# A change to a kernel

A Trainium2 kernel in raw Bass. Each change is traced through the code before it is run; then its result is given, and at the end why.

## The inputs

From the reference program:

~~~python
D_MODEL = 1024
BATCH = 1
SEQ = 512
DEPTH = 2
HEAD_DIM = 64
ROPE_DIM = HEAD_DIM // 4
ROPE_THETA = 500000.0
NORM_EPS = 1e-6
Q_BLOCK = 128
D_FF = 4 * D_MODEL
A_HEADS = 8
A_NOPE = HEAD_DIM - ROPE_DIM
A_KV_RANK = 256
IDX_HEADS = 8
IDX_DIM = 64
TOPK_MAX = 256
B_HEADS = 8
C_HEADS = 16
C_KV_GROUPS = 2
C_HPG = C_HEADS // C_KV_GROUPS
CMP_LEN = 32
CMP_STRIDE = 16
CMP_HIDDEN = 2 * HEAD_DIM
SEL_LEN = 64
SEL_N_MAX = 16
WINDOW = 512
N_BRANCH = 3
FORCE_SCORE = 1e4
AB_WIDTHS = (A_HEADS * HEAD_DIM, A_KV_RANK, ROPE_DIM, IDX_HEADS * IDX_DIM, IDX_DIM, IDX_HEADS,
             B_HEADS * HEAD_DIM, B_HEADS * HEAD_DIM, B_HEADS * HEAD_DIM, B_HEADS)
AB_IN = sum(AB_WIDTHS)
C_WIDTHS = (C_HEADS * HEAD_DIM,) + (C_KV_GROUPS * HEAD_DIM,) * 6 + (C_HEADS * N_BRANCH,)
C_IN = sum(C_WIDTHS)
MIX_WIDTH_AB = (A_HEADS + B_HEADS) * HEAD_DIM
MIX_WIDTH_C = C_HEADS * HEAD_DIM
N_EVEN = (DEPTH + 1) // 2
N_ODD = DEPTH // 2
DEPTH_2 = 1
CHUNK = 64
DA_HEADS = 4
DA_HEAD_DIM = 64
def setup_inputs(seed=0):
    out = dict(first_inputs(seed))
    for name, value in second_inputs(seed + 1).items():
        if name != "x":
            out[name + "_2"] = value
    return out
def setup_inputs(seed=0):
    import zlib
    import numpy as np
    out = dict(_drawn_inputs(seed))
    spreads = {}
    factors = {'a_kv_norm': 5.487,
     'a_kidx_norm': 2.954,
     'c_pe_k': 25.96,
     'c_pe_v': 5.017,
     'qn_g_2': 8.0,
     'kn_g_2': 5.425,
     'lam_q1_2': 5.761,
     'lam_k1_2': 5.164,
     'lam_q2_2': 10.753,
     'lam_k2_2': 2.804,
     'subln_g_2': 15.058,
     'sb_out_g_2': 13.511,
     'b_router_g_2': 21.704,
     'b_router_e_2': 23.264,
     'g_ffn_2': 5.74}
    for name, (base, spread) in spreads.items():
        noise = np.random.default_rng([zlib.crc32(name.encode()), seed]).standard_normal(out[name].shape)
        drawn = base * np.exp(spread * noise) if base else spread * noise
        out[name] = __import__('jax').numpy.asarray(drawn.astype(out[name].dtype))
    for name, factor in factors.items():
        out[name] = (out[name] * factor).astype(out[name].dtype)
    return out
~~~

## The kernel

This version passes the check below. Parts that the changes do not touch are left out, as marked.

~~~python
from contextlib import ExitStack
import numpy as np
import concourse.bass as bass
from concourse import mybir
from concourse.alu_op_type import AluOpType as ALU
F32 = mybir.dt.float32
I32 = mybir.dt.int32
U32 = mybir.dt.uint32
ACT = mybir.ActivationFunctionType
AX = mybir.AxisListType
P = 128
T = 512
D = 1024
KT = D // P
NB = T // P
D_FF = 4096
FT = D_FF // P
EPS = 1e-6
NEG = -1e30
TAKEN = -3e38
RING = 8
HD = 64
SCALE = HD ** -0.5
ROPE = 16
TOPK = 128
N_CMP, CMP_LEN, CMP_STRIDE = 31, 32, 16
NE, NG, EPG = 32, 4, 8
EH = 512
CAP = 128
BUCKETS = 32
LV = 640
LAMBDA_INIT = 0.8 - 0.6
N_AB, N_C, N_2, N_O = 24, 16, 24, 8
CH_AB = 0
CH_ABO = CH_AB + N_AB
CH_M0 = CH_ABO + N_O
CH_C = CH_M0 + 2 * FT
CH_CO = CH_C + N_C
CH_M1 = CH_CO + N_O
CH_2 = CH_M1 + 2 * FT
CH_2O = CH_2 + N_2
N_CH = CH_2O + N_O
def shape_constants():
    p = np.arange(P)
    f = np.float32
    c = {}
    c["ident"] = np.eye(P)
    c["ones"] = np.ones((P, P))
    c["pair_ones"] = (p[:, None] // HD == p[None, :] // HD)
# ... lines 50 to 81 left out
    ok = (n[None, None, :] < N_CMP) & (n[None, None, :] * CMP_STRIDE + CMP_LEN - 1 <= t)
    ok = np.repeat(ok[:, :, None, :], 2, axis=2)
    c["cmp_add"] = np.where(ok, 0.0, NEG).reshape(P, -1)
    c["cmp_one"] = ok.reshape(P, -1)
# ... lines 86 to 93 left out
    c["buckets"] = oh
    c["iota"] = np.broadcast_to(np.arange(T), (P, T))
    c["rev8"] = np.broadcast_to(8.0 - np.arange(8), (P, 8))
    c["token"] = np.arange(NB)[None, :] * P + p[:, None]
    c["slot"] = p[:, None]
    return {n: np.ascontiguousarray(a, dtype=f) for n, a in c.items()}
class Packed:
    def __init__(self, parts):
        self.at, w = {}, 0
        for name, a in parts.items():
            self.at[name] = (w, a.shape[1])
            w += a.shape[1]
        self.width = w
        self.array = np.concatenate(list(parts.values()), axis=1)
    def view(self, ap, name):
        o, w = self.at[name]
        return ap[:, o:o + w]
def chunks(w):
    k, n = w.shape
    a = w.reshape(k // D, KT, P, n // P, P)
    return a.transpose(3, 0, 2, 1, 4).reshape(-1, P, KT * P)
def columns(w, cols):
    out = np.zeros((w.shape[0], len(cols)), w.dtype)
    cols = np.asarray(cols)
    out[:, cols >= 0] = w[:, cols[cols >= 0]]
    return out
def lay_out(i):
# ... lines 121 to 153 left out
    a["router"] = tiles(np.concatenate([i["w_router_g_2"][0], i["w_router_e_2"][0]], 1))
    e1 = lambda w: w.reshape(NE, KT, P, EH).transpose(0, 2, 1, 3).reshape(NE, P, KT * EH)
    a["e1"], a["e3"] = e1(i["w1_2"][0]), e1(i["w3_2"][0])
    a["e2"] = i["w2_2"][0].reshape(NE, EH // P, P, D).transpose(0, 2, 1, 3).reshape(NE, P, -1)
    col = lambda v: v.reshape(-1, P).T
    row = lambda v: np.broadcast_to(v.reshape(1, -1), (P, v.size))
# ... lines 160 to 175 left out
class Engine:
    def __init__(self, eng, sem):
        self.eng, self.sem, self.n = eng, sem, 0
    def done(self, ins):
        ins.then_inc(self.sem, 1)
        self.n += 1
        return self.sem, self.n
    def wait(self, *ticks):
        for t in ticks:
            if t is not None:
                self.eng.wait_ge(*t)
class Landing:
    def __init__(self, ap, sem):
        self.ap, self.sem = ap, sem
    def load(self, by, src, *released, dst=None):
        by.wait(*released)
        by.eng.dma_start(self.ap if dst is None else dst, src).then_inc(self.sem, 16)
    def wait(self, reader):
        reader.eng.wait_ge(self.sem, 16)
        reader.eng.sem_clear(self.sem)
class Events(dict):
    def __missing__(self, name):
        return None
class Core:
    def __init__(self):
        self.ev, self.names = Events(), 0
def program(nc, t, cpack, vpack, out, upto=None):
    core = Core()
    core.nc, core.t, core.cpack, core.vpack, core.out = nc, t, cpack, vpack, out
    with ExitStack() as stack:
        core.stack = stack
        begin(core)
        layer_ab(core)
        if upto != "a0":
            mlp(core, CH_M0, "g_m0")
        if upto not in ("a0", "m0"):
            layer_c(core)
        if upto not in ("a0", "m0", "a1"):
            mlp(core, CH_M1, "g_m1")
            norm(core, "g_fin", core.x)
        if upto not in ("a0", "m0", "a1", "fn"):
            layer_2(core)
        if upto is not None:
            dump_x(core)
            return
        moe(core)
def sb(core, name, shape, dt=F32, stack=None):
    core.names += 1
    return (stack or core.stack).enter_context(core.nc.sbuf_tensor(f"{name}_{core.names}", shape, dt)).ap()
def sem(core, name):
    return core.stack.enter_context(core.nc.semaphore(name))
def landing(core, name, shape, stack=None, dt=F32):
    return Landing(sb(core, name, shape, dt, stack), sem(core, "landed_" + name))
def barrier(core):
    for e in core.engines:
        if e.n:
            e.wait((e.sem, e.n))
    core.nc.multi_engine_barrier(list(core.nc.engines), sems_to_clear=core.ticks)
    for e in core.engines:
        e.n = 0
    core.ev.clear()
def loop(core, n):
    barrier(core)
    return core.nc.Fori(0, n)
def const(core, name):
    return core.cpack.view(core.consts, name)
def vec(core, name):
    return core.vpack.view(core.vecs.ap, name)
def begin(core):
    nc, t = core.nc, core.t
    names = ["PE", "ACT", "DVE", "POOL", "SP"]
    sems = [sem(core, "tick_" + n) for n in names]
    assert [s.num for s in sems] == list(range(sems[0].num, sems[0].num + 5))
    core.ticks = range(sems[0].num, sems[0].num + 5)
    engs = [nc.tensor, nc.scalar, nc.vector, nc.gpsimd, nc.sync]
    core.engines = [Engine(e, s) for e, s in zip(engs, sems)]
    core.pe, core.act, core.dve, core.pool, core.sp = core.engines
    core.x = sb(core, "x", [P, KT, T])
    core.u = sb(core, "u", [P, KT, T])
    core.small = sb(core, "small", [P, 512])
    core.rs = sb(core, "rs", [P, T])
    core.sq = [sb(core, f"square{b}", [P, T]) for b in range(2)]
    core.eps = sb(core, "eps", [P, 1])
    core.bank = [core.stack.enter_context(nc.psum_tensor(f"bank{b}", [P, T], F32)).ap() for b in range(8)]
    core.free = [None] * 8
    core.vecs = landing(core, "vecs", [P, core.vpack.width])
    core.cland = landing(core, "consts", [P, core.cpack.width])
    core.consts = core.cland.ap
    core.dense = core.stack.enter_context(ExitStack())
    core.ring = [landing(core, f"ring{s}", [P, KT, P], core.dense) for s in range(RING)]
    xl = Landing(core.x, sem(core, "landed_x"))
    xl.load(core.sp, t["xT"])
    core.cland.load(core.sp, t["consts"])
    core.vecs.load(core.sp, t["vecs"])
    for s in range(RING):
        core.ring[s].load(core.sp, chunk(core, s))
    for e in (core.pe, core.act, core.dve, core.pool):
        for l in (xl, core.cland, core.vecs):
            e.eng.wait_ge(l.sem, 16)
    core.dve.done(core.dve.eng.memset(core.eps, EPS))
    barrier(core)
def chunk(core, at):
    if isinstance(at, int):
        w = core.t["dense"][at:at + 1]
    else:
        w = core.t["dense"][bass.ds(at, 1)]
    return w.rearrange("o p (k m) -> p (o k) m", m=P)
def tile_products(core, slot, rhs, bank, start=True, stop=True, after=()):
    core.pe.wait(core.ev["bank read", bank] if start else None, *after)
    core.ring[slot].wait(core.pe)
    for k in range(KT):
        ins = core.pe.eng.matmul(core.bank[bank], core.ring[slot].ap[:, k, :], rhs(k),
                                 start=start and k == 0, stop=stop and k == KT - 1)
    return core.pe.done(ins)
def refill(core, slot, at, used):
    if at is None:
        return
    core.ring[slot].load(core.sp, chunk(core, at), used)
def evacuate(core, bank, dst, tick, n, after=()):
    e = (core.act, core.dve)[n % 2]
    e.wait(tick, *after)
    if n % 2:
        t = e.done(e.eng.tensor_copy(dst, core.bank[bank]))
    else:
        t = e.done(e.eng.copy(dst, core.bank[bank]))
    core.ev["bank read", bank] = t
    return t
def project(core, first, n, y):
    with loop(core, n // RING) as i:
        for j in range(RING):
            tick = tile_products(core, j, lambda k: core.u[:, k, :], j)
            refill(core, j, i * RING + (first + j + RING), tick)
            evacuate(core, j, y[:, bass.ds(i * RING + j, 1), :].rearrange("p o t -> p (o t)"), tick, j)
        barrier(core)
def add_projection(core, first, ready=()):
    for j in range(N_O):
        tick = tile_products(core, j, lambda k: core.u[:, k, :], j, after=ready)
        nxt = first + j + RING
        refill(core, j, nxt if nxt < N_CH else None, tick)
        core.dve.wait(tick)
        core.ev["bank read", j] = core.dve.done(core.dve.eng.tensor_tensor(
            core.x[:, j, :], core.x[:, j, :], core.bank[j], ALU.add))
    barrier(core)
def sum_squares(core, tiles, weights, bank, after=()):
    for k, src in enumerate(tiles):
        sq = core.sq[k % 2]
        core.act.wait(core.ev["square summed", k % 2], *after)
        t = core.act.done(core.act.eng.activation(sq, src, ACT.Square))
        core.pe.wait(t, core.ev["bank read", bank] if k == 0 else None)
        core.ev["square summed", k % 2] = core.pe.done(core.pe.eng.matmul(
            core.bank[bank], weights, sq, start=k == 0, stop=k == len(tiles) - 1))
    return core.ev["square summed", (len(tiles) - 1) % 2]
def inverse_root(core, dst, src, n, width_tick):
    core.act.wait(width_tick)
    t = core.act.done(core.act.eng.activation(dst, src, ACT.Ln, bias=core.eps[0:dst.shape[0]], scale=1.0 / n))
    core.act.wait(t)
    return t, core.act.done(core.act.eng.activation(dst, dst, ACT.Exp, scale=-0.5))
def norm(core, gain, dst):
    tick = sum_squares(core, [core.x[:, k, :] for k in range(KT)], const(core, "ones"), 7)
    core.ev["bank read", 7], t = inverse_root(core, core.rs, core.bank[7], D, tick)
    core.dve.wait(t)
    for k in range(KT):
        t = core.dve.done(core.dve.eng.scalar_tensor_tensor(
            dst[:, k, :], core.x[:, k, :], vec(core, gain)[:, k:k + 1], core.rs, ALU.mult, ALU.mult))
    barrier(core)
def mlp(core, first, gain):
    norm(core, gain, core.u)
    with ExitStack() as st:
        h = sb(core, "h", [P, FT, T], stack=st)
        r = [sb(core, f"relu{b}", [P, T], stack=st) for b in range(2)]
        with loop(core, FT // RING) as i:
            used = [None, None]
            for j in range(RING):
                tick = tile_products(core, j, lambda k: core.u[:, k, :], j)
                refill(core, j, i * RING + (first + j + RING), tick)
                core.act.wait(tick, used[j % 2])
                t = core.act.done(core.act.eng.activation(r[j % 2], core.bank[j], ACT.Relu))
                core.ev["bank read", j] = t
# ... lines 354 to 369 left out
def rope(core, dst, src, c, s, bank, tmp, ready=()):
    core.pe.wait(core.ev["bank read", bank], *ready)
    t = core.pe.done(core.pe.eng.matmul(core.bank[bank], const(core, "swap"), src, start=True, stop=True))
    core.dve.wait(*ready)
    core.dve.done(core.dve.eng.tensor_tensor(tmp[:, 0:T], src, const(core, c), ALU.mult))
    core.dve.wait(t)
    t = core.ev["bank read", bank] = core.dve.done(core.dve.eng.tensor_tensor(tmp[:, T:], core.bank[bank], const(core, s), ALU.mult))
    core.dve.wait(t)
    return core.dve.done(core.dve.eng.tensor_tensor(dst, tmp[:, 0:T], tmp[:, T:], ALU.add))
def to_tokens(core, dst, tiles, after=()):
    for b in range(NB):
        bank = b % 4
        core.pe.wait(core.ev["bank read", bank], *after)
        for m, src in enumerate(tiles):
            ins = core.pe.eng.transpose(core.bank[bank][:, m * P:(m + 1) * P], src[:, b * P:(b + 1) * P], const(core, "ident"))
# ... lines 385 to 387 left out
        copy = e.eng.tensor_copy if b % 2 else e.eng.copy
# ... lines 389 to 391 left out
def staged(core, units):
    depth = max(len(u) for u in units)
    for step in range(len(units) + depth - 1):
        for s in reversed(range(depth)):
            n = step - s
            if 0 <= n < len(units) and s < len(units[n]):
                units[n][s]()
def soft_buffers(core, st):
    core.E = [sb(core, f"exp{b}", [P, T], stack=st) for b in range(3)]
    core.ET = [sb(core, f"expT{b}", [P, T], stack=st) for b in range(2)]
    core.qs = sb(core, "q_pair", [P, T], stack=st)
    core.ks = sb(core, "k_pair", [P, T], stack=st)
    core.ro = sb(core, "rope_tmp", [P, 2 * T], stack=st)
    core.on = sb(core, "o_tokens", [P, NB, P], stack=st)
def softmax(core, n, b, logits, mask, ready):
# ... lines 407 to 409 left out
    def first():
        core.pe.wait(core.ev["bank read", lb], *ready)
        w = P * (b + 1)
        note["logits"] = core.pe.done(logits(core.bank[lb][:, 0:w], b))
    def second():
        w = P * (b + 1)
        core.dve.wait(note["logits"], core.ev["exp turned", n % 3])
        t = core.ev["bank read", lb] = core.dve.done(core.dve.eng.tensor_tensor_reduce(
            e[:, 0:w], core.bank[lb][:, 0:w], mask(b), -1.0, 3.0e38, ALU.add, ALU.min, neg))
        core.act.wait(t)
        note["exp"] = core.act.done(core.act.eng.activation(
            e[:, 0:w], e[:, 0:w], ACT.Exp, bias=neg, scale=-1.0, accum_out=total))
    note["e"], note["total"] = e, total
    return [first, second], note
def times_values(core, n, b, note, key, values, width, out, finish):
    tb, ob = 3 + n % 2, 5 + n % 2
    eT = core.ET[n % 2]
    def third():
        w = P * (b + 1)
        core.pe.wait(note[key], core.ev["bank read", tb])
        for j in range(b + 1):
            ins = core.pe.eng.transpose(core.bank[tb][:, j * P:(j + 1) * P], note["e"][:, j * P:(j + 1) * P], const(core, "ident"))
        t = core.pe.done(ins)
        core.ev["exp turned", note.get("slot", n % 3)] = t
        en = (core.act, core.dve)[n % 2]
        en.wait(t, core.ev["expT used", n % 2])
        copy = en.eng.tensor_copy if n % 2 else en.eng.copy
        note["eT"] = core.ev["bank read", tb] = en.done(copy(eT[:, 0:w], core.bank[tb][:, 0:w]))
    def fourth():
        core.pe.wait(note["eT"], core.ev["bank read", ob])
        for j in range(b + 1):
            ins = core.pe.eng.matmul(core.bank[ob][:, 0:width], eT[:, j * P:(j + 1) * P], values(j),
                                     start=j == 0, stop=j == b)
        t = core.ev["expT used", n % 2] = core.pe.done(ins)
        finish(core.bank[ob][:, 0:width], t, ob)
    return [third, fourth]
def normalised(core, n, dst, note):
    inv = core.small[:, 128 + n:129 + n]
    def finish(product, tick, ob):
        core.dve.wait(note["exp"])
        t = core.dve.done(core.dve.eng.reciprocal(inv, note["total"]))
        core.dve.wait(t, tick)
        core.ev["heads written"] = core.ev["bank read", ob] = core.dve.done(core.dve.eng.tensor_scalar(dst, product, inv, None, ALU.mult))
    return finish
def store_heads(core, m, ready, bank=7):
    core.pe.wait(core.ev["bank read", bank], *ready)
    for b in range(NB):
        ins = core.pe.eng.transpose(core.bank[bank][:, b * P:(b + 1) * P], core.on[:, b, :], const(core, "ident"))
    t = core.pe.done(ins)
    core.act.wait(t)
    core.ev["bank read", bank] = core.act.done(core.act.eng.copy(
        core.u[:, bass.ds(m, 1), :].rearrange("p o t -> p (o t)"), core.bank[bank]))
def causal(core, b):
    return const(core, "causal")[:, T - P * (b + 1):T]
def pair_products(core, a, q=None, k=None):
    q, k = q if q is not None else core.qs, k if k is not None else core.ks
    r = slice(a * HD, (a + 1) * HD)
    def logits(out, b):
        return core.pe.eng.matmul(out, q[r, b * P:(b + 1) * P], k[r, 0:P * (b + 1)], start=True, stop=True)
    return logits
def layer_ab(core):
    nc, pe, act, dve = core.nc, core.pe, core.act, core.dve
    norm(core, "g_a0", core.u)
    with ExitStack() as st:
        y = sb(core, "y_ab", [P, N_AB, T], stack=st)
        AQ, AQI, BQ, BK, CKV, MI, MF, BV = 0, 4, 8, 12, 16, 18, 19, 20
# ... lines 476 to 485 left out
        add = sb(core, "dsa_mask", [P, 3, T], stack=st)
# ... lines 487 to 561 left out
        for h in range(8):
            for r, src in ((0, a), (32, s)):
                row = HD * (h % 2) + r
                core.sp.eng.dma_start(cum[row:row + 1, h // 2, :], src[h:h + 1]).then_inc(cum_l.sem, 16)
        dve.eng.wait_ge(cum_l.sem, 16 * 16)
        t = dve.done(dve.eng.memset(fl, 0.0))
        t = dve.done(dve.eng.memset(fr, 0.0))
# ... lines 569 to 601 left out
            def products(a):
                main = pair_products(core, a)
                def logits(out, b):
                    r = slice(a * HD, (a + 1) * HD)
                    pe.eng.matmul(out, core.qs[r, b * P:(b + 1) * P], core.ks[r, 0:P * (b + 1)], start=True, stop=False)
                    return pe.eng.matmul(out, fl[r, b * P:(b + 1) * P], fr[r, 0:P * (b + 1)], start=False, stop=True)
                return logits
# ... lines 609 to 611 left out
def pair_attention(core, m, qt, products, mask, values, out=None):
    units, n = [], 0
    for b in range(NB):
        for a in range(2):
            s, note = softmax(core, n, b, products(a), mask, (qt,))
            dst = core.on[:, b, a * HD:(a + 1) * HD]
            val = lambda j, a=a: values[:, j, bass.ds(m * P + a * HD, HD)]
            units.append(s + times_values(core, n, b, note, "exp", val, HD, None, normalised(core, n, dst, note)))
            n += 1
    staged(core, units)
    store_heads(core, m if out is None else out, (core.ev["heads written"],))
def layer_c(core):
    pe, act, dve = core.pe, core.act, core.dve
    norm(core, "g_a1", core.u)
    with ExitStack() as st:
        y = sb(core, "y_c", [P, N_C, T], stack=st)
        KC, KS, KW, VC, VS, VW, GL = 8, 9, 10, 11, 12, 13, 14
# ... lines 629 to 657 left out
        xg = {n: sb(core, f"win_{n}", [P, CMP_LEN, 32], stack=st) for n in "kv"}
# ... lines 659 to 785 left out
    add_projection(core, CH_CO)
def gated(core, n, dst, note, gate, key, after):
    inv = core.small[:, 128 + n:129 + n]
    def finish(product, tick, ob):
        core.dve.wait(note["exp"])
        t = core.dve.done(core.dve.eng.reciprocal(inv, note["total"]))
        core.dve.wait(t, *after)
        t = core.dve.done(core.dve.eng.tensor_tensor(inv, inv, gate, ALU.mult))
        core.dve.wait(t, tick, core.ev["gated", key])
        core.ev["heads written"] = core.ev["bank read", ob] = core.ev["gated", key] = core.dve.done(
            core.dve.eng.scalar_tensor_tensor(dst, product, inv, dst, ALU.mult, ALU.add))
    return finish
def layer_2(core):
    pe, act, dve = core.pe, core.act, core.dve
    norm(core, "g_a2", core.u)
    with ExitStack() as st:
        y = sb(core, "y_2", [P, N_2, T], stack=st)
        DQ, DK, DV, SQ, SK, SV = 0, 4, 8, 12, 16, 20
# ... lines 804 to 812 left out
        scr = core.nc.dram_tensor("bias_scratch", [4, P * LV], F32, kind="Internal").ap()
# ... lines 814 to 826 left out
        for h in range(4):
            src = scr[h, P - 1:P - 1 + P * (LV - 1)].rearrange("(p c) -> p c", c=LV - 1)[:, 0:T]
            core.sp.eng.dma_start(bf.ap[:, h, :], src).then_inc(bf.sem, 16)
        lam = core.small[:, 400:404]
        lt = core.E[0][:, 0:P]
# ... lines 832 to 844 left out
        dve.done(dve.eng.tensor_scalar(gq, vec(core, "g_qn"), SCALE, None, ALU.mult))
        dve.eng.wait_ge(bf.sem, 64)
        t = dve.done(dve.eng.tensor_tensor(bf.ap, bf.ap, const(core, "chunked").unsqueeze(1).to_broadcast([P, 4, T]), ALU.add))
        bm = sb(core, "bias_head", [P, T], stack=st)
# ... lines 849 to 877 left out
        with loop(core, 4) as m:
# ... lines 879 to 882 left out
            for a in range(2):
                r = slice(a * HD, (a + 1) * HD)
                spt, zt, at = {}, {}, {}
                for j in range(3, -1, -1):
# ... lines 887 to 894 left out
                    core.ev["bank read", j] = zt[j] = t
                    dve.wait(t, core.ev["exp turned", j % 2])
                    t = dve.done(dve.eng.scalar_tensor_tensor(e, z, -1.0, z, ALU.mult, ALU.min))
                    act.wait(t)
# ... lines 899 to 903 left out
                for j in range(3, -1, -1):
# ... lines 905 to 916 left out
                    at[j] = act.done(act.eng.activation(zs[j][:, 0:w], zs[j][:, 0:w], ACT.Exp))
                pe.wait(core.ev["bank read", 6], *at.values())
                for b in range(NB):
                    for j in range(b + 1):
                        ins = pe.eng.matmul(core.bank[6][:, b * HD:(b + 1) * HD], zs[j][:, P * (b - j):P * (b - j + 1)],
                                            vb[:, j, bass.ds(m * P + a * HD, HD)], start=j == 0, stop=j == b)
                t = pe.done(ins)
                z_free = [t] * 4
                dve.wait(t)
                core.ev["bank read", 6] = core.ev["heads written"] = dve.done(dve.eng.tensor_copy(
                    core.on[:, :, r], core.bank[6][:, 0:NB * HD].rearrange("p (b d) -> p b d", d=HD)))
            head_norm(core, sq, core.on, 2 * NB, HD, vec(core, "sb_g").unsqueeze(1).to_broadcast([P, 2 * NB, HD]))
            store_heads(core, m + 4, (core.ev["heads written"],))
            barrier(core)
    add_projection(core, CH_2O)
def difference(core, b, n0, n1, note0, note1, lam):
    def stage():
        dve, w = core.dve, P * (b + 1)
        inv = core.small[:, 128 + 2 * b:130 + 2 * b]
# ... lines 936 to 943 left out
        t = dve.done(dve.eng.scalar_tensor_tensor(note0["e"][:, 0:w], note0["e"][:, 0:w], inv[:, 0:1], note1["e"][:, 0:w],
                                                  ALU.mult, ALU.subtract))
        core.ev["exp turned", n1 % 3] = t
        note0["diff"], note0["slot"] = t, n0 % 3
    return stage
def plain(core, b):
    def finish(product, tick, ob):
        core.dve.wait(tick)
        core.ev["heads written"] = core.ev["bank read", ob] = core.dve.done(core.dve.eng.tensor_copy(core.on[:, b, :], product))
    return finish
def head_norm(core, sq, o, n, width, gain):
    act, dve = core.act, core.dve
    st = core.small[:, 320:320 + n]
    ov = o.rearrange("p b d -> p (b d)").rearrange("p (n w) -> p n w", w=width)
    sv = sq.rearrange("p b d -> p (b d)").rearrange("p (n w) -> p n w", w=width)
    act.wait(core.ev["heads written"])
    t = act.done(act.eng.activation(sq, o, ACT.Square))
    dve.wait(t)
# ... lines 962 to 965 left out
    dve.wait(t)
    core.ev["heads written"] = dve.done(dve.eng.tensor_tensor(ov, ov, gain, ALU.mult))
def dump_x(core):
    s = sem(core, "dumped")
    core.sp.eng.dma_start(core.out, core.x).then_inc(s, 16)
    core.sp.eng.wait_ge(s, 16)
def moe(core):
    nc, pe, act, dve, pool, sp = core.nc, core.pe, core.act, core.dve, core.pool, core.sp
    core.dense.close()
    st = core.stack
    half = KT * EH // 2
    core.w = [{(n, h): landing(core, f"{n}_{q}{h}", [P, half], st) for n in ("e1", "e3", "e2") for h in range(2)}
              for q in range(2)]
    for q in range(2):
        for key in core.w[q]:
            load_expert(core, q, key, q)
    norm(core, "g_ffn", core.u)
    core.hscr = nc.dram_tensor("h_tokens", [T, D], F32, kind="Internal").ap()
    core.yscr = nc.dram_tensor("y_pairs", [2 * T, D], F32, kind="Internal").ap()
    core.meta = sb(core, "meta", [P, NB, NE, 4])
    core.pos = sb(core, "pos", [P, NB, NE])
    core.S = sb(core, "slot_onehot", [P, NB, P])
    core.xg = sb(core, "xg", [P, D])
    core.xT = [sb(core, f"xT{q}", [P, KT, P]) for q in range(2)]
    core.hN = sb(core, "hN", [P, EH])
    core.sig = sb(core, "sig", [P, EH])
    core.hT = sb(core, "hT", [P, EH // P, P])
    core.oN = [sb(core, f"oN{q}", [P, D]) for q in range(2)]
    core.mt = [sb(core, f"mt{q}", [P, 4]) for q in range(2)]
    core.idx = [sb(core, f"idx{q}", [P, 2], I32) for q in range(2)]
    core.gathered, core.scattered = sem(core, "gathered"), sem(core, "scattered")
    core.slot_out = sb(core, "slot_out", [P, 1])
    count = sb(core, "count", [P, 2], I32)
    route(core, count)
    dve.done(dve.eng.memset(core.xg, 0.0))
    barrier(core)
    dispatch(core, 0, 0, 0, 0)
    turn(core, 0, 0)
    for e in range(2):
        expert(core, e, e, e + 1, refill=e + 2)
    barrier(core)
    with nc.Fori(1, NE // 2 - 1) as i:
        for q in range(2):
            expert(core, q, i * 2 + q, i * 2 + (q + 1), refill=i * 2 + (q + 2))
        barrier(core)
    expert(core, 0, NE - 2, NE - 1)
    expert(core, 1, NE - 1, None)
    pool.eng.wait_ge(core.scattered, NE * 16)
    barrier(core)
    most = nc.values_load(count[0:1, 0:1], min_val=0, max_val=T)
    with nc.If(most > CAP):
        with nc.Fori(0, NE) as e:
            with nc.Fori(1, T // CAP) as c:
                for key in core.w[0]:
                    load_expert(core, 0, key, e)
                block = e * (T // CAP - 1) + (c + (NE - 1))
                dispatch(core, 0, e, c, block)
                turn(core, 0, block)
                expert(core, 0, block, None)
                core.pool.eng.wait_ge(core.scattered, block * 16 + 16)
                core.pool.eng.sem_inc(core.pool.sem, 1)
                core.pool.n += 1
                barrier(core)
    nc.end_ifs()
    barrier(core)
    add_choices(core)
def load_expert(core, q, key, e, *used):
    name, h = key
    w = core.t[name][e:e + 1] if isinstance(e, int) else core.t[name][bass.ds(e, 1)]
    n = core.w[q][key].ap.shape[1]
    core.w[q][key].load(core.sp, w[:, :, h * n:(h + 1) * n].rearrange("o p n -> p (o n)"), *used)
def first_of_equals(core, onehot, values, best, tmp, mr, n):
    dve = core.dve
    bc = lambda v: v.unsqueeze(2).to_broadcast([P, NB, n])
    t = dve.done(dve.eng.tensor_tensor(tmp, values, bc(best), ALU.is_equal))
    dve.wait(t)
    t = dve.done(dve.eng.tensor_tensor(tmp, tmp, const(core, "rev8")[:, 0:n].unsqueeze(1).to_broadcast([P, NB, n]), ALU.mult))
    dve.wait(t)
    t = dve.done(dve.eng.tensor_reduce(mr, tmp, AX.X, ALU.max))
    dve.wait(t)
    t = dve.done(dve.eng.tensor_tensor(onehot, tmp, bc(mr), ALU.is_equal))
    dve.wait(t)
def route(core, count):
    pe, act, dve = core.pe, core.act, core.dve
    with ExitStack() as st:
        wr = landing(core, "w_router", [P, KT, NG + NE], st)
        wr.load(core.sp, core.t["router"])
        stage = [sb(core, f"h_stage{q}", [P, D], stack=st) for q in range(2)]
        stored = [sem(core, f"h_stored{q}") for q in range(2)]
        for b in range(NB):
            for h in range(2):
                bank = 4 + 2 * (b % 2) + h
                pe.wait(core.ev["bank read", bank])
                for k in range(4):
                    ins = pe.eng.transpose(core.bank[bank][:, k * P:(k + 1) * P], core.u[:, 4 * h + k, b * P:(b + 1) * P], const(core, "ident"))
                t = pe.done(ins)
                e = (act, dve)[h]
                e.wait(t)
                if b >= 2:
                    e.eng.wait_ge(stored[b % 2], 16 * (b // 2))
                copy = e.eng.tensor_copy if h else e.eng.copy
                t = core.ev["bank read", bank] = e.done(copy(stage[b % 2][:, h * T:(h + 1) * T], core.bank[bank]))
                core.sp.wait(t)
            core.sp.eng.dma_start(core.hscr[b * P:(b + 1) * P, :], stage[b % 2]).then_inc(stored[b % 2], 16)
        wr.wait(pe)
        n = NG + NE
        pe.wait(core.ev["bank read", 0])
        for b in range(NB):
            for k in range(KT):
                ins = pe.eng.matmul(core.bank[0][:, b * n:(b + 1) * n], core.u[:, k, b * P:(b + 1) * P], wr.ap[:, k, :],
                                    start=k == 0, stop=k == KT - 1)
        t = pe.done(ins)
# ... lines 1078 to 1091 left out
        def step(ins):
            dve.wait(dve.done(ins))
# ... lines 1094 to 1126 left out
        flat = lambda v: v.rearrange("p b g e -> p b (g e)")
        tok = const(core, "token").unsqueeze(2).to_broadcast([P, NB, NE])
        step(dve.eng.tensor_copy(core.meta[:, :, :, 0], tok))
        step(dve.eng.scalar_tensor_tensor(flat(big), tok, 2.0, flat(a2), ALU.mult, ALU.add))
        step(dve.eng.tensor_copy(core.meta[:, :, :, 1], flat(big)))
        step(dve.eng.tensor_tensor(flat(a1), flat(a1), bc(g1, NE), ALU.mult))
        step(dve.eng.tensor_tensor(flat(a2), flat(a2), bc(g2, NE), ALU.mult))
        step(dve.eng.tensor_tensor(core.meta[:, :, :, 2], flat(a1), flat(a2), ALU.add))
        step(dve.eng.memset(core.meta[:, :, :, 3], 1.0))
        mf = flat(m)
        pe.wait((dve.sem, dve.n))
        for b in range(NB):
            ins = pe.eng.matmul(core.bank[1][:, b * NE:(b + 1) * NE], const(core, "tri_before"), mf[:, b, :], start=True, stop=b == 0)
            for j in range(b):
                ins = pe.eng.matmul(core.bank[1][:, b * NE:(b + 1) * NE], const(core, "ones"), mf[:, j, :], start=False, stop=j == b - 1)
        for b in range(NB):
            ins = pe.eng.matmul(core.bank[2][:, 0:NE], const(core, "ones"), mf[:, b, :], start=b == 0, stop=b == NB - 1)
        dve.wait(pe.done(ins))
        step(dve.eng.tensor_tensor(core.pos, mf, core.bank[1][:, 0:NB * NE].rearrange("p (b e) -> p b e", e=NE), ALU.mult))
        step(dve.eng.tensor_tensor(core.pos, core.pos, mf, ALU.add))
        step(dve.eng.tensor_scalar(core.pos, core.pos, -1.0, None, ALU.add))
        step(dve.eng.tensor_reduce(gm[:, 0:1], core.bank[2][:, 0:NE], AX.X, ALU.max))
        step(dve.eng.tensor_copy(count[:, 0:1], gm[:, 0:1]))
        dve.done(dve.eng.memset(core.slot_out, float(4 * T)))
        for q in range(2):
            core.pool.eng.wait_ge(stored[q], 32)
            core.sp.eng.wait_ge(stored[q], 32)
        barrier(core)
def dispatch(core, q, e, c, scatters):
    pe, dve, pool = core.pe, core.dve, core.pool
    dve.eng.wait_ge(core.scattered, scatters * 16)
    iota = const(core, "iota")[:, c * CAP:(c + 1) * CAP] if isinstance(c, int) else const(core, "iota")[:, bass.ds(c * CAP, CAP)]
    at = slice(e, e + 1) if isinstance(e, int) else bass.ds(e, 1)
    for b in range(NB):
        t = dve.done(dve.eng.tensor_scalar(core.S[:, b, :], iota, core.pos[:, b, at], None, ALU.is_equal))
    pe.wait(t, core.ev["bank read", 7])
    for b in range(NB):
        ins = pe.eng.matmul(core.bank[7][:, 0:4], core.S[:, b, :], core.meta[:, b, at, :].rearrange("p o c -> p (o c)"),
                            start=b == 0, stop=b == NB - 1)
    t = pe.done(ins)
    dve.wait(t)
    mt, idx = core.mt[q], core.idx[q]
    t = core.ev["bank read", 7] = dve.done(dve.eng.tensor_copy(mt, core.bank[7][:, 0:4]))
    dve.wait(t)
    t = dve.done(dve.eng.tensor_scalar(mt[:, 3:4], mt[:, 3:4], -4.0 * T, 4.0 * T, ALU.mult, ALU.add))
    dve.wait(t)
    t = dve.done(dve.eng.tensor_scalar(idx, mt[:, 0:2], mt[:, 3:4], None, ALU.add))
    pool.wait(t, core.ev["xg turned"])
    pool.eng.indirect_dma_start(core.xg, None, core.hscr, bass.IndirectOffsetOnAxis(ap=idx[:, 0:1].bitcast(U32), axis=0),
                                bounds_check=T - 1, oob_is_err=False).then_inc(core.gathered, 16)
def turn(core, q, block):
    pe = core.pe
    pe.eng.wait_ge(core.gathered, block * 16 + 16)
    for h in range(2):
        pe.wait(core.ev["bank read", h])
        for k in range(4):
            kk = 4 * h + k
            ins = pe.eng.transpose(core.bank[h][:, k * P:(k + 1) * P], core.xg[:, kk * P:(kk + 1) * P], const(core, "ident"))
        t = pe.done(ins)
        e = (core.act, core.dve)[h]
        e.wait(t, core.ev["xT used", q])
        copy = e.eng.tensor_copy if h else e.eng.copy
        core.ev["bank read", h] = e.done(copy(core.xT[q][:, 4 * h:4 * h + 4, :].rearrange("p k t -> p (k t)"), core.bank[h]))
    core.ev["xg turned"] = t
    core.ev["xT written"] = (core.ev["bank read", 0], core.ev["bank read", 1])
def expert(core, q, block, nxt, refill=None):
    pe, act, dve, pool = core.pe, core.act, core.dve, core.pool
    w, xT = core.w[q], core.xT[q]
    pe.wait(*(core.ev["xT written"] or ()))
    def product(bank, name):
        pe.wait(core.ev["bank read", bank])
        for h in range(2):
            w[name, h].wait(pe)
            for k in range(4):
                ins = pe.eng.matmul(core.bank[bank], xT[:, 4 * h + k, :], w[name, h].ap[:, k * EH:(k + 1) * EH],
                                    start=h + k == 0, stop=h == 1 and k == 3)
            t = pe.done(ins)
            if refill is not None:
                load_expert(core, q, (name, h), refill, t)
        return t
    t = product(2, "e1")
    act.wait(t, core.ev["hN turned"])
    t1 = act.done(act.eng.activation(core.sig, core.bank[2], ACT.Exp, scale=-1.0))
    dve.wait(t1)
    dve.wait(dve.done(dve.eng.tensor_scalar(core.sig, core.sig, 1.0, None, ALU.add)))
    dve.wait(dve.done(dve.eng.reciprocal(core.sig, core.sig)))
    t1 = core.ev["bank read", 2] = dve.done(dve.eng.tensor_tensor(core.sig, core.sig, core.bank[2], ALU.mult))
    if nxt is not None:
        dispatch(core, 1 - q, nxt, 0, block)
    t = core.ev["xT used", q] = product(3, "e3")
    dve.wait(t, t1)
    th = core.ev["bank read", 3] = dve.done(dve.eng.tensor_tensor(core.hN, core.sig, core.bank[3], ALU.mult))
    if nxt is not None:
        turn(core, 1 - q, block + 1)
    pe.wait(th, core.ev["bank read", 4])
    for k in range(EH // P):
        ins = pe.eng.transpose(core.bank[4][:, k * P:(k + 1) * P], core.hN[:, k * P:(k + 1) * P], const(core, "ident"))
    t = core.ev["hN turned"] = pe.done(ins)
    act.wait(t, core.ev["hT used"])
    t = core.ev["bank read", 4] = act.done(act.eng.copy(core.hT.rearrange("p k t -> p (k t)"), core.bank[4]))
    pe.wait(t, core.ev["bank read", 5], core.ev["bank read", 6])
    for h in range(2):
        w["e2", h].wait(pe)
        for k in range(2):
            for n in range(2):
                ins = pe.eng.matmul(core.bank[5 + n], core.hT[:, 2 * h + k, :], w["e2", h].ap[:, k * D + n * T:k * D + (n + 1) * T],
                                    start=h + k == 0, stop=h == 1 and k == 1)
        t = pe.done(ins)
        if refill is not None:
            load_expert(core, q, ("e2", h), refill, t)
    core.ev["hT used"] = t
    gate, o = core.mt[q][:, 2:3], core.oN[q]
    for en in (act, dve):
        en.wait(t)
        en.eng.wait_ge(core.scattered, block * 16)
    core.ev["bank read", 5] = act.done(act.eng.activation(o[:, 0:T], core.bank[5], ACT.Copy, scale=gate))
    core.ev["bank read", 6] = dve.done(dve.eng.tensor_scalar(o[:, T:], core.bank[6], gate, None, ALU.mult))
    pool.wait(core.ev["bank read", 5], core.ev["bank read", 6])
    pool.eng.indirect_dma_start(core.yscr, bass.IndirectOffsetOnAxis(ap=core.idx[q][:, 1:2].bitcast(U32), axis=0), o, None,
                                bounds_check=2 * T - 1, oob_is_err=False).then_inc(core.scattered, 16)
def add_choices(core):
    pe, act, dve, sp = core.pe, core.act, core.dve, core.sp
    pairs = [Landing(core.u[:, 4 * q:4 * q + 4, :].rearrange("p k t -> p (k t)"), sem(core, f"pairs{q}")) for q in range(2)]
    outs = [core.oN[q] for q in range(2)]
    out_sem = [sem(core, f"out{q}") for q in range(2)]
    y = core.yscr.rearrange("(t c) d -> t (c d)", c=2)
    used = [None, None]
    for b in range(NB):
        q = b % 2
        pairs[q].load(sp, y[b * P:(b + 1) * P, :], used[q])
        pr = pairs[q].ap
        pairs[q].wait(dve)
        if b >= 2:
            dve.eng.wait_ge(out_sem[q], 16)
        t = dve.done(dve.eng.tensor_tensor(outs[q], pr[:, 0:D], pr[:, D:], ALU.add))
        used[q] = t
        dve.wait(t)
        for h in range(2):
            bank = 2 * q + h
            pe.wait(core.ev["bank read", bank])
            for k in range(4):
                ins = pe.eng.transpose(core.bank[bank][:, k * P:(k + 1) * P], core.x[:, 4 * h + k, b * P:(b + 1) * P], const(core, "ident"))
            dve.wait(pe.done(ins))
            o = outs[q][:, h * T:(h + 1) * T]
            t = core.ev["bank read", bank] = dve.done(dve.eng.tensor_tensor(o, o, core.bank[bank], ALU.add))
        act.wait(t)
        act.eng.dma_start(core.out[b * P:(b + 1) * P, :], outs[q]).then_inc(out_sem[q], 16)
    for q in range(2):
        sp.eng.wait_ge(out_sem[q], 32)
def kernel(**inputs):
    import concourse.bacc as bacc
    from concourse.bass_utils import run_bass_kernel_spmd
    arrays, vpack = lay_out({n: np.asarray(a) for n, a in inputs.items()})
    cpack = Packed(shape_constants())
    arrays["consts"], arrays["vecs"] = cpack.array, vpack.array
    arrays = {n: np.ascontiguousarray(a) for n, a in arrays.items()}
    nc = bacc.Bacc("TRN2", target_bir_lowering=False, num_devices=1)
    t = {n: nc.dram_tensor("in_" + n, a.shape, mybir.dt.from_np(a.dtype), kind="ExternalInput").ap() for n, a in arrays.items()}
    out = nc.dram_tensor("out", [T, D], F32, kind="ExternalOutput").ap()
# ... lines 1286 to 1289 left out
~~~

## The check

Each version is built for the chip and then run in the instruction-level simulator with its race detector on. The run must end, and the outputs must be finite and agree with the reference within bounds. A version can fail by a data race, a semaphore race, a deadlock, NaN or inf, wrong values, a read of memory that it has not written, or a refusal by the build. The simulator fills memory that was never written with NaN and refuses most reads of bytes that still belong to an earlier tile. The race detector takes semaphore waits and drains, with what follows from them, as order. Queue order serves between TensorE's matmuls and transposes, except in the row-tile case below; on another engine it does not order a compute instruction's write after an earlier compute instruction's read, whatever the distance. It also counts as data races, when nothing orders them, two engines on one PSUM bank and 32-partition quadrant, reads included; two matmuls from different row tiles of one tiling mode into one bank and quadrant; and two Pool instructions in which different Q7 cores both read or both write the same 16 partitions, the cores being counted from each operand's start partition. A wait on an engine's compute instruction covers its earlier compute instructions. Most reads of SBUF or PSUM bytes last written under another tensor's name are refused, padding included.

## Change 1, to the kernel above

~~~diff
--- before.py
+++ after.py
@@ -27,6 +27,7 @@
 NE, NG, EPG = 32, 4, 8
 EH = 512
 CAP = 128
+SETS = 4
 BUCKETS = 32
 LV = 640
 LAMBDA_INIT = 0.8 - 0.6
@@ -226,11 +227,12 @@
     return core.stack.enter_context(core.nc.semaphore(name))
 def landing(core, name, shape, stack=None, dt=F32):
     return Landing(sb(core, name, shape, dt, stack), sem(core, "landed_" + name))
-def barrier(core):
+def barrier(core, pool=True):
     for e in core.engines:
         if e.n:
             e.wait((e.sem, e.n))
-    core.nc.multi_engine_barrier(list(core.nc.engines), sems_to_clear=core.ticks)
+    meet = [e for e in core.nc.engines if pool or e != mybir.EngineType.Pool]
+    core.nc.multi_engine_barrier(meet, sems_to_clear=core.ticks)
     for e in core.engines:
         e.n = 0
     core.ev.clear()
@@ -990,27 +992,30 @@
     core.hN = sb(core, "hN", [P, EH])
     core.sig = sb(core, "sig", [P, EH])
     core.hT = sb(core, "hT", [P, EH // P, P])
-    core.oN = [sb(core, f"oN{q}", [P, D]) for q in range(2)]
-    core.mt = [sb(core, f"mt{q}", [P, 4]) for q in range(2)]
-    core.idx = [sb(core, f"idx{q}", [P, 2], I32) for q in range(2)]
-    core.gathered, core.scattered = sem(core, "gathered"), sem(core, "scattered")
+    core.oN = [sb(core, f"oN{j}", [P, D]) for j in range(SETS)]
+    core.mt = [sb(core, f"mt{j}", [P, 4]) for j in range(SETS)]
+    core.idx = [sb(core, f"idx{j}", [P, 2], I32) for j in range(SETS)]
+    core.gathered, core.scattered = sem(core, "gathered"), [sem(core, f"scattered{j}") for j in range(SETS)]
+    core.idx_ready, core.o_ready = sem(core, "idx_ready"), sem(core, "o_ready")
     core.slot_out = sb(core, "slot_out", [P, 1])
     count = sb(core, "count", [P, 2], I32)
     route(core, count)
     dve.done(dve.eng.memset(core.xg, 0.0))
     barrier(core)
-    dispatch(core, 0, 0, 0, 0)
-    turn(core, 0, 0)
+    dispatch(core, 0, 0, 0, 0)()
+    for h in range(2):
+        turn(core, 0, 0, h)
     for e in range(2):
-        expert(core, e, e, e + 1, refill=e + 2)
-    barrier(core)
-    with nc.Fori(1, NE // 2 - 1) as i:
-        for q in range(2):
-            expert(core, q, i * 2 + q, i * 2 + (q + 1), refill=i * 2 + (q + 2))
-        barrier(core)
-    expert(core, 0, NE - 2, NE - 1)
-    expert(core, 1, NE - 1, None)
-    pool.eng.wait_ge(core.scattered, NE * 16)
+        expert(core, e, e, 0, e + 1, refill=e + 2)
+    barrier(core, pool=False)
+    with nc.Fori(0, (NE - 4) // SETS) as i:
+        for s in range(2, 2 + SETS):
+            expert(core, s % SETS, i * SETS + s, i + s // SETS, i * SETS + (s + 1), refill=i * SETS + (s + 2))
+        barrier(core, pool=False)
+    for e in (NE - 2, NE - 1):
+        expert(core, e % SETS, e, e // SETS, e + 1 if e + 1 < NE else None)
+    for j in range(SETS):
+        pool.eng.wait_ge(core.scattered[j], NE // SETS * 16)
     barrier(core)
     most = nc.values_load(count[0:1, 0:1], min_val=0, max_val=T)
     with nc.If(most > CAP):
@@ -1018,11 +1023,13 @@
             with nc.Fori(1, T // CAP) as c:
                 for key in core.w[0]:
                     load_expert(core, 0, key, e)
-                block = e * (T // CAP - 1) + (c + (NE - 1))
-                dispatch(core, 0, e, c, block)
-                turn(core, 0, block)
-                expert(core, 0, block, None)
-                core.pool.eng.wait_ge(core.scattered, block * 16 + 16)
+                extra = e * (T // CAP - 1) + (c - 1)
+                rounds = extra + NE // SETS
+                dispatch(core, 0, e, c, rounds)()
+                for h in range(2):
+                    turn(core, 0, extra + NE, h)
+                expert(core, 0, extra + NE, rounds, None)
+                core.pool.eng.wait_ge(core.scattered[0], rounds * 16 + 16)
                 core.pool.eng.sem_inc(core.pool.sem, 1)
                 core.pool.n += 1
                 barrier(core)
@@ -1050,7 +1057,7 @@
     with ExitStack() as st:
         wr = landing(core, "w_router", [P, KT, NG + NE], st)
         wr.load(core.sp, core.t["router"])
-        stage = [sb(core, f"h_stage{q}", [P, D], stack=st) for q in range(2)]
+        stage = core.oN[0:2]
         stored = [sem(core, f"h_stored{q}") for q in range(2)]
         for b in range(NB):
             for h in range(2):
@@ -1152,50 +1159,56 @@
             core.pool.eng.wait_ge(stored[q], 32)
             core.sp.eng.wait_ge(stored[q], 32)
         barrier(core)
-def dispatch(core, q, e, c, scatters):
+def dispatch(core, j, e, c, rounds):
     pe, dve, pool = core.pe, core.dve, core.pool
-    dve.eng.wait_ge(core.scattered, scatters * 16)
     iota = const(core, "iota")[:, c * CAP:(c + 1) * CAP] if isinstance(c, int) else const(core, "iota")[:, bass.ds(c * CAP, CAP)]
     at = slice(e, e + 1) if isinstance(e, int) else bass.ds(e, 1)
+    dve.wait(core.ev["S used"])
     for b in range(NB):
-        t = dve.done(dve.eng.tensor_scalar(core.S[:, b, :], iota, core.pos[:, b, at], None, ALU.is_equal))
-    pe.wait(t, core.ev["bank read", 7])
-    for b in range(NB):
-        ins = pe.eng.matmul(core.bank[7][:, 0:4], core.S[:, b, :], core.meta[:, b, at, :].rearrange("p o c -> p (o c)"),
-                            start=b == 0, stop=b == NB - 1)
+        slots = dve.done(dve.eng.tensor_scalar(core.S[:, b, :], iota, core.pos[:, b, at], None, ALU.is_equal))
+    def rest():
+        pe.wait(slots, core.ev["bank read", 7])
+        for b in range(NB):
+            ins = pe.eng.matmul(core.bank[7][:, 0:4], core.S[:, b, :], core.meta[:, b, at, :].rearrange("p o c -> p (o c)"),
+                                start=b == 0, stop=b == NB - 1)
+        t = core.ev["S used"] = pe.done(ins)
+        dve.wait(t)
+        dve.eng.wait_ge(core.scattered[j], rounds * 16)
+        mt, idx = core.mt[j], core.idx[j]
+        t = core.ev["bank read", 7] = dve.done(dve.eng.tensor_copy(mt, core.bank[7][:, 0:4]))
+        dve.wait(t)
+        t = dve.done(dve.eng.tensor_scalar(mt[:, 3:4], mt[:, 3:4], -4.0 * T, 4.0 * T, ALU.mult, ALU.add))
+        dve.wait(t)
+        dve.eng.tensor_scalar(idx, mt[:, 0:2], mt[:, 3:4], None, ALU.add).then_inc(core.idx_ready, 1)
+        pool.eng.wait_ge(core.idx_ready, 1)
+        pool.eng.sem_clear(core.idx_ready)
+        pool.eng.indirect_dma_start(core.xg, None, core.hscr, bass.IndirectOffsetOnAxis(ap=idx[:, 0:1].bitcast(U32), axis=0),
+                                    bounds_check=T - 1, oob_is_err=False).then_inc(core.gathered, 16)
+    return rest
+def turn(core, q, block, h):
+    pe = core.pe
+    if h == 0:
+        pe.eng.wait_ge(core.gathered, block * 16 + 16)
+    pe.wait(core.ev["bank read", h])
+    for k in range(4):
+        kk = 4 * h + k
+        ins = pe.eng.transpose(core.bank[h][:, k * P:(k + 1) * P], core.xg[:, kk * P:(kk + 1) * P], const(core, "ident"))
     t = pe.done(ins)
-    dve.wait(t)
-    mt, idx = core.mt[q], core.idx[q]
-    t = core.ev["bank read", 7] = dve.done(dve.eng.tensor_copy(mt, core.bank[7][:, 0:4]))
-    dve.wait(t)
-    t = dve.done(dve.eng.tensor_scalar(mt[:, 3:4], mt[:, 3:4], -4.0 * T, 4.0 * T, ALU.mult, ALU.add))
-    dve.wait(t)
-    t = dve.done(dve.eng.tensor_scalar(idx, mt[:, 0:2], mt[:, 3:4], None, ALU.add))
-    pool.wait(t, core.ev["xg turned"])
-    pool.eng.indirect_dma_start(core.xg, None, core.hscr, bass.IndirectOffsetOnAxis(ap=idx[:, 0:1].bitcast(U32), axis=0),
-                                bounds_check=T - 1, oob_is_err=False).then_inc(core.gathered, 16)
-def turn(core, q, block):
-    pe = core.pe
-    pe.eng.wait_ge(core.gathered, block * 16 + 16)
-    for h in range(2):
-        pe.wait(core.ev["bank read", h])
-        for k in range(4):
-            kk = 4 * h + k
-            ins = pe.eng.transpose(core.bank[h][:, k * P:(k + 1) * P], core.xg[:, kk * P:(kk + 1) * P], const(core, "ident"))
-        t = pe.done(ins)
-        e = (core.act, core.dve)[h]
-        e.wait(t, core.ev["xT used", q])
-        copy = e.eng.tensor_copy if h else e.eng.copy
-        core.ev["bank read", h] = e.done(copy(core.xT[q][:, 4 * h:4 * h + 4, :].rearrange("p k t -> p (k t)"), core.bank[h]))
-    core.ev["xg turned"] = t
-    core.ev["xT written"] = (core.ev["bank read", 0], core.ev["bank read", 1])
-def expert(core, q, block, nxt, refill=None):
+    e = (core.act, core.dve)[h]
+    e.wait(t, core.ev["xT used", q])
+    copy = e.eng.tensor_copy if h else e.eng.copy
+    core.ev["bank read", h] = core.ev["xT written", h] = e.done(
+        copy(core.xT[q][:, 4 * h:4 * h + 4, :].rearrange("p k t -> p (k t)"), core.bank[h]))
+def expert(core, j, block, rounds, nxt, refill=None):
     pe, act, dve, pool = core.pe, core.act, core.dve, core.pool
+    q, after = j % 2, (j + 1) % SETS
     w, xT = core.w[q], core.xT[q]
-    pe.wait(*(core.ev["xT written"] or ()))
+    if nxt is not None:
+        rest = dispatch(core, after, nxt, 0, rounds + 1 if after == 0 else rounds)
     def product(bank, name):
         pe.wait(core.ev["bank read", bank])
         for h in range(2):
+            pe.wait(core.ev["xT written", h])
             w[name, h].wait(pe)
             for k in range(4):
                 ins = pe.eng.matmul(core.bank[bank], xT[:, 4 * h + k, :], w[name, h].ap[:, k * EH:(k + 1) * EH],
@@ -1207,24 +1220,26 @@
     t = product(2, "e1")
     act.wait(t, core.ev["hN turned"])
     t1 = act.done(act.eng.activation(core.sig, core.bank[2], ACT.Exp, scale=-1.0))
+    if nxt is not None:
+        rest()
     dve.wait(t1)
     dve.wait(dve.done(dve.eng.tensor_scalar(core.sig, core.sig, 1.0, None, ALU.add)))
     dve.wait(dve.done(dve.eng.reciprocal(core.sig, core.sig)))
     t1 = core.ev["bank read", 2] = dve.done(dve.eng.tensor_tensor(core.sig, core.sig, core.bank[2], ALU.mult))
-    if nxt is not None:
-        dispatch(core, 1 - q, nxt, 0, block)
     t = core.ev["xT used", q] = product(3, "e3")
     dve.wait(t, t1)
     th = core.ev["bank read", 3] = dve.done(dve.eng.tensor_tensor(core.hN, core.sig, core.bank[3], ALU.mult))
     if nxt is not None:
-        turn(core, 1 - q, block + 1)
+        turn(core, 1 - q, block + 1, 0)
     pe.wait(th, core.ev["bank read", 4])
     for k in range(EH // P):
         ins = pe.eng.transpose(core.bank[4][:, k * P:(k + 1) * P], core.hN[:, k * P:(k + 1) * P], const(core, "ident"))
     t = core.ev["hN turned"] = pe.done(ins)
     act.wait(t, core.ev["hT used"])
     t = core.ev["bank read", 4] = act.done(act.eng.copy(core.hT.rearrange("p k t -> p (k t)"), core.bank[4]))
-    pe.wait(t, core.ev["bank read", 5], core.ev["bank read", 6])
+    if nxt is not None:
+        turn(core, 1 - q, block + 1, 1)
+    pe.wait(t)
     for h in range(2):
         w["e2", h].wait(pe)
         for k in range(2):
@@ -1235,15 +1250,17 @@
         if refill is not None:
             load_expert(core, q, ("e2", h), refill, t)
     core.ev["hT used"] = t
-    gate, o = core.mt[q][:, 2:3], core.oN[q]
-    for en in (act, dve):
-        en.wait(t)
-        en.eng.wait_ge(core.scattered, block * 16)
-    core.ev["bank read", 5] = act.done(act.eng.activation(o[:, 0:T], core.bank[5], ACT.Copy, scale=gate))
-    core.ev["bank read", 6] = dve.done(dve.eng.tensor_scalar(o[:, T:], core.bank[6], gate, None, ALU.mult))
-    pool.wait(core.ev["bank read", 5], core.ev["bank read", 6])
-    pool.eng.indirect_dma_start(core.yscr, bass.IndirectOffsetOnAxis(ap=core.idx[q][:, 1:2].bitcast(U32), axis=0), o, None,
-                                bounds_check=2 * T - 1, oob_is_err=False).then_inc(core.scattered, 16)
+    gate, o = core.mt[j][:, 2:3], core.oN[j]
+    act.wait(t)
+    act.eng.wait_ge(core.scattered[j], rounds * 16)
+    act.eng.activation(o[:, 0:T], core.bank[5], ACT.Copy, scale=gate).then_inc(core.o_ready, 1)
+    dve.wait(t)
+    dve.eng.wait_ge(core.scattered[j], rounds * 16)
+    dve.eng.tensor_scalar(o[:, T:], core.bank[6], gate, None, ALU.mult).then_inc(core.o_ready, 1)
+    pool.eng.wait_ge(core.o_ready, 2)
+    pool.eng.sem_clear(core.o_ready)
+    pool.eng.indirect_dma_start(core.yscr, bass.IndirectOffsetOnAxis(ap=core.idx[j][:, 1:2].bitcast(U32), axis=0), o, None,
+                                bounds_check=2 * T - 1, oob_is_err=False).then_inc(core.scattered[j], 16)
 def add_choices(core):
     pe, act, dve, sp = core.pe, core.act, core.dve, core.sp
     pairs = [Landing(core.u[:, 4 * q:4 * q + 4, :].rearrange("p k t -> p (k t)"), sem(core, f"pairs{q}")) for q in range(2)]
~~~

### Trace

1. The hunks in order:
 - `SETS = 4` is new.
 - `barrier` gains `pool=False`, which leaves Pool out of the meeting while `core.ticks` are still cleared.
 - `moe`: `oN`, `mt` and `idx` go from 2 to 4 copies. `scattered` becomes four semaphores. `idx_ready` and `o_ready` are new. The steady loop covers four experts a trip.
 - The overflow branch gets `extra` and `rounds`.
 - `route`: `stage = core.oN[0:2]` replaces two tensors.
 - `dispatch` splits into the S one-hots and `rest`. Pool waits on `idx_ready`, not on a tick and "xg turned".
 - `turn` does one half per call (banks 0, 1).
 - `expert` takes `j` and `rounds`. The waits on "bank read" 5 and 6 go, and `o_ready` replaces ticks for the scatter.

2. Indices. The prologue runs experts 0 and 1 with rounds 0. The loop has (32-4)//4 = 7 trips. Trip 0 runs s = 2..5, experts 2..5, with sets 2,3,0,1 and rounds 0,0,1,1. Trip 3 runs experts 14..17 with rounds 3,3,4,4. Trip 6 runs 26..29 with rounds 6,6,7,7, and the last refill is 6*4+5+2 = 31. The tail runs 30 and 31 in sets 2 and 3 with rounds 7. Each set scatters 8 times, and the final wait is `NE // SETS * 16` = 128. For the next expert, `rounds + 1 if after == 0` gives 1 at expert 3 for expert 4. The counts agree.

3. Is space changed? `oN` grows by 2 x 4 KiB, but `route` loses two 4 KiB stages at its own peak. `mt` and `idx` add 48 bytes before padding. The total cannot be formed because the constants' width is left out, and the growth is small. The staging bytes keep one name. SP and Pool both wait on `stored[q], 32` before the barrier, so ACT and DVE cannot overwrite `oN[0]` or `oN[1]` under the store.

4. Banks 5 and 6 lost their waits. Does PE of expert n+1 write bank 5 while ACT of expert n reads it? PE waits on `t`, the hT copy on ACT, which comes after the bank 5 activation on ACT; a wait on an engine's compute instruction covers its earlier compute ones. For bank 6, PE waits on `th`, a DVE tick after the previous bank 6 read. The same two waits work after a barrier, even though the untracked last instructions are not counted in `e.n`. Both banks are ordered.

5. Does Pool outside the barrier meet a cleared tick? In the loop Pool waits only on `idx_ready`, `o_ready` and nothing in `core.ticks`. `pool.n` is 0 there. The other barriers, apart from the one right before the loop, include Pool. No wait of Pool can see the clear.

6. xg: does gather n+2 overwrite rows that PE still transposes? Transposes of xg for expert n+1 are issued in expert n. The dispatch matmuls of expert n+1 follow them on PE. DVE waits on those matmuls before the instruction that raises `idx_ready`, and Pool waits on that. The missing "xg turned" is covered by this chain. S is guarded by `core.ev["S used"]`, and after a barrier by the PE tick.

7. `idx_ready`: DVE raises it once per expert, and Pool waits for 1 and clears before the gather. Can the next raise come before the clear? The next raise needs PE's dispatch matmul, which lies behind `pe.eng.wait_ge(core.gathered, ...)` of the gather issued after the clear. Ordered, for every dispatch.

8. `mt[j]` and `idx[j]` are rewritten after `dve.eng.wait_ge(core.scattered[j], rounds * 16)`. The earlier scatter from that set starts after ACT and DVE used the gate, so its completion covers both. `oN[j]` has the same wait on ACT and on DVE. No set is reused early.

9. `o_ready`: ACT and DVE each add 1; Pool does `wait_ge(core.o_ready, 2)`, `sem_clear`, scatter. What holds back the increments of expert n+1 until the clear for n? In the middle, take n = 14. Pool's list is: wait and clear for 14, scatter 14, then in expert 15 wait `idx_ready`, gather for 16. PE in expert 15 runs `turn(..., block + 1, 0)`, which waits on that gather, before the e2 matmuls. ACT and DVE of 15 wait on those matmuls. So the increments of 15 come after the clear of 14.

10. The same chain at the end. Expert 30 dispatches 31: Pool issues gather 31, then waits on `o_ready` for 30, clears, scatters 30. Expert 31 is called with `nxt` None, so it has no `rest`, no gather and no `turn`. Its ACT path is `act.wait(t)`, `wait_ge(scattered[3], 7 * 16)`, activation with `then_inc(core.o_ready, 1)`. `scattered[3]` reaching 112 tells of the scatter of expert 27. The gather that PE had waited for was number 31, before the wait of 30 on Pool.

11. Could another wait of expert 31 order it? PE waits on "xT written", on weight landings issued by SP after PE ticks of expert 29, and on DVE and ACT ticks. None of these comes from Pool after its clear for 30. There is no barrier between 30 and 31. So the increments of 31 are unordered with Pool's wait and clear for 30. If Pool came late, the clear could take them away and the next `wait_ge(core.o_ready, 2)` would never be met. This is a semaphore race by order, though timing usually hides it.

12. The overflow branch: each extra block has `nxt` None too, but Pool waits on `scattered[0]` and joins a full barrier before the next. Entry follows a full barrier. That branch closes.

13. Scatters of the neighbouring experts 30 and 31 may now be in flight together into `yscr`, since each set waits only for its own. Do they touch the same bytes? The destination is token times two plus choice, so real rows differ, and empty slots land at 4T, past `bounds_check`. By actual rows there is no overlap. The full formation of choices is partly left out in `route`. Only a tracker that takes the whole tensor would object, which the printed rules do not say.

14. New operands: the idx write uses the same int32 form as before, and the Copy activation with `scale=gate` keeps its memories. Half `turn` calls keep bank 0 on ACT and bank 1 on DVE, and product waits "xT written" per half, matching tiles 0..3 and 4..7. Last-half order: `turn` h=1 precedes e2 on PE; its copy needs "xT used", set in expert n-1, so no cycle.

15. Weighing: data hazards close, counts close, no cycle was found. The one open place is `o_ready` between experts 30 and 31, where the gather that ordered every earlier pair is absent. The forecast is a semaphore race reported there; the second possibility is a pass if the detector judges only the order that timing gives.

Verdict before the run: it fails with a semaphore race (chance of passing: 24 in 100).

### Result

The version failed with a semaphore race.

~~~text
SemaphoreRace: Activation (I-7118) increments semaphore 143:o_ready from 0 to 1 but is not ordered after Pool (I-7048), which cleared it: on hardware the increment may land before that and be discarded.
~~~

## Trying a fix

Steps 10 and 11 found it: Activation I-7118 is expert 31's raise of semaphore 143, `o_ready`, from 0 to 1; Pool I-7048 is the clear for expert 30. One semaphore per set puts each raise behind its existing `core.scattered[j]` wait, hence behind the last clear.

~~~diff
--- before.py
+++ after.py
@@ -997,5 +997,5 @@
     core.idx = [sb(core, f"idx{j}", [P, 2], I32) for j in range(SETS)]
     core.gathered, core.scattered = sem(core, "gathered"), [sem(core, f"scattered{j}") for j in range(SETS)]
-    core.idx_ready, core.o_ready = sem(core, "idx_ready"), sem(core, "o_ready")
+    core.idx_ready, core.o_ready = sem(core, "idx_ready"), [sem(core, f"o_ready{j}") for j in range(SETS)]
     core.slot_out = sb(core, "slot_out", [P, 1])
     count = sb(core, "count", [P, 2], I32)
@@ -1254,10 +1254,10 @@
     act.wait(t)
     act.eng.wait_ge(core.scattered[j], rounds * 16)
-    act.eng.activation(o[:, 0:T], core.bank[5], ACT.Copy, scale=gate).then_inc(core.o_ready, 1)
+    act.eng.activation(o[:, 0:T], core.bank[5], ACT.Copy, scale=gate).then_inc(core.o_ready[j], 1)
     dve.wait(t)
     dve.eng.wait_ge(core.scattered[j], rounds * 16)
-    dve.eng.tensor_scalar(o[:, T:], core.bank[6], gate, None, ALU.mult).then_inc(core.o_ready, 1)
-    pool.eng.wait_ge(core.o_ready, 2)
-    pool.eng.sem_clear(core.o_ready)
+    dve.eng.tensor_scalar(o[:, T:], core.bank[6], gate, None, ALU.mult).then_inc(core.o_ready[j], 1)
+    pool.eng.wait_ge(core.o_ready[j], 2)
+    pool.eng.sem_clear(core.o_ready[j])
     pool.eng.indirect_dma_start(core.yscr, bass.IndirectOffsetOnAxis(ap=core.idx[j][:, 1:2].bitcast(U32), axis=0), o, None,
                                 bounds_check=2 * T - 1, oob_is_err=False).then_inc(core.scattered[j], 16)
~~~

Expert 31 raises `o_ready[3]`, last cleared for expert 27. Pool issues scatter 27 after that clear, and ACT and DVE wait for `scattered[3]` to reach 112, which needs that scatter. The same holds for every set and in the overflow branch. Three more semaphores are taken. The remaining risk is a hidden fault: neighbouring scatters into `yscr` in flight together, or an overflow path that the first run did not reach. Chance of passing: 85 in 100.

The patched version passed the check.

The run confirms that the race on `o_ready` is gone; the patched version was not run on a chip. It cures the fault: existing `core.scattered[j]` waits supply the order, so no wait is added and no part of the change is given up, only three more semaphores taken. That I-7118 and I-7048 belong to experts 31 and 30 is inferred. Whether the overflow branch was entered is not shown.

## Why change 1 failed

The rule comes from the message: an increment must be ordered after the clear that precedes it, or it may be discarded.

The kernel before change 1 gave Pool tick waits, never cleared between these experts. On a chip the engines are unsynchronized, as the Trainium skill states, so a late Pool could lose a count and hang at its `wait_ge(core.o_ready, 2)` for expert 31; not run.

The trace in hindsight. The forecast of the trace was right, and by the right cause. Recounted: 7 trips, last loop expert 29, 8 scatters per set, 112 for expert 27, 48 bytes for `mt` and `idx`; all stand. Steps 9, 10 and 11 decide the case and hold. Step 13 rested partly on left-out lines of `route`; the neighbouring scatters of 30 and 31 into `yscr` may still overlap in time in the patched version, so the pass settles its doubt for the simulator. Step 11's remark that timing usually hides the race is a guess.

To carry over. When per-use ticks are replaced by a semaphore that the waiter clears, find for each next increment what orders it after that clear, and repeat this for the last trip, where a skipped prefetch may have been the only such link.
